# A change to a kernel

A Trainium2 kernel in Tile. Each change is traced through the code before it is run; then its result is given, and at the end why.

## The inputs

From the reference program:

~~~python
D_MODEL = 1024
BATCH = 1
SEQ = 512
DEPTH = 2
DEC_BATCH = 1
DEC_SEQ = 32
PAST_LEN = 1024
CHUNK = 64
Q_BLOCK = 128
GMLP_CHUNK = 128
D_A = D_MODEL // 4
N_A_HEADS = 4
A_HEAD = D_A // N_A_HEADS
D_B = D_MODEL // 2
N_B_HEADS = 8
V_DIM = D_B // N_B_HEADS
NOPE_DIM = 64
ROPE_DIM = 32
Q_LORA = 384
KV_LORA = 256
ROPE_THETA = 10000.0
ATTN_SCALE = (NOPE_DIM + ROPE_DIM) ** -0.5
D_C = D_MODEL // 4
N_C_BLOCKS = 4
C_HEAD = D_C // N_C_BLOCKS
LRU_CONV = 4
LRU_C = 8.0
D_MIX = D_A + D_B + D_C
IN_SPLITS = (D_A, D_A, Q_LORA, KV_LORA, ROPE_DIM, D_C, D_C)
D_IN = sum(IN_SPLITS)
D_FF = 2816
FFN_CONV = 3
ALPHA = (2.0 * DEPTH) ** 0.25
BETA = (8.0 * DEPTH) ** -0.25
LN_EPS = 1e-5
RMS_EPS = 1e-6
kernel_name = "hymba_style_gmlp_mla_rglru_streaming_step"
~~~

The reference program's inputs, by name, type and shape:

~~~text
x_prompt: float32 [1, 512, 1024]
x_sample: float32 [1, 32, 1024]
cache_kv_latent: float32 [2, 1, 1024, 256]
cache_k_rope: float32 [2, 1, 1024, 32]
state_lru_h: float32 [2, 1, 256]
state_lru_conv: float32 [2, 1, 3, 256]
state_ffn_conv: float32 [2, 1, 2, 5632]
ln1_g: float32 [2, 1024]
ln1_b: float32 [2, 1024]
ln2_g: float32 [2, 1024]
ln2_b: float32 [2, 1024]
w_in: float32 [2, 1024, 1696]
w_o: float32 [2, 1024, 1024]
gmlp_w_s: float32 [2, 4, 128, 128]
gmlp_b_s: float32 [2, 4, 128]
mla_q_norm_g: float32 [2, 384]
mla_w_uq: float32 [2, 384, 768]
mla_kv_norm_g: float32 [2, 256]
mla_w_uk: float32 [2, 256, 8, 64]
mla_w_uv: float32 [2, 256, 8, 64]
lru_conv_w: float32 [2, 4, 256]
lru_conv_b: float32 [2, 256]
lru_w_r: float32 [2, 4, 64, 64]
lru_b_r: float32 [2, 256]
lru_w_i: float32 [2, 4, 64, 64]
lru_b_i: float32 [2, 256]
lru_lam: float32 [2, 256]
ffn_w_up: float32 [2, 1024, 5632]
ffn_conv_w: float32 [2, 3, 5632]
ffn_conv_b: float32 [2, 5632]
ffn_w_down: float32 [2, 2816, 1024]
~~~

## The kernel

This version passes the check below. Parts that the changes do not touch are left out, as marked.

~~~python
from contextlib import ExitStack
import concourse.bass as bass
import concourse.tile as tile
from concourse import mybir
from concourse._compat import with_exitstack
F32 = mybir.dt.float32
F32R = mybir.dt.float32r
BF16 = mybir.dt.bfloat16
AF = mybir.ActivationFunctionType
ALU = mybir.AluOpType
AX = mybir.AxisListType
DEPTH = 2
D = 1024
SEQ = 512
DEC = 32
PAST = 1024
W = 548
HW = 274
S0 = 516
PG = 552
D_FF = 2816
# ... lines 22 to 25 left out
SCALE = 96 ** -0.5
# ... lines 27 to 33 left out
C_BS = 59
NVA = 63
C_NG1 = 63
C_NG2 = 71
F_W = 0
F_B = 132
F_ST = 176
NVF = 264
@with_exitstack
def trunk_kernel(ctx: ExitStack, tc: tile.TileContext, i, o, k):
    nc = tc.nc
    pool = ctx.enter_context(tc.tile_pool(name="sb", bufs=1))
    psum = ctx.enter_context(tc.tile_pool(name="ps", bufs=1, space=bass.MemoryType.PSUM))
    dram = ctx.enter_context(tc.tile_pool(name="dr", bufs=1, space=bass.MemoryType.DRAM))
    BUFS = dict(pg=28, pt=12, kb=8, pp=6, wr=3, wh=5, wl=5)
    def page(name, dt=F32, tag="pg"):
        return pool.tile([128, PG], dt, tag=tag, name=name, bufs=BUFS[tag])
    def bank(name, tag="ps"):
        return psum.tile([128, 512], F32, tag=tag, name=name, bufs={"ps": 5, "ss": 3}[tag])
    def const(shape, dt, name, bufs=1):
        return pool.tile(shape, dt, tag=name, name=name, bufs=bufs)
    def act(out, in_, func=AF.Copy, **kw):
        nc.scalar.activation(out=out, in_=in_, func=func, **kw)
    def tt(out, a, b, op, e=None):
        (e or nc.vector).tensor_tensor(out=out, in0=a, in1=b, op=op)
    def stt(out, a, s, b, op0, op1):
        nc.vector.scalar_tensor_tensor(out=out, in0=a, scalar=s, in1=b, op0=op0, op1=op1)
    def tsc(out, a, s1, s2, op0, op1=None, e=None):
        if op1 is None:
            (e or nc.vector).tensor_scalar(out=out, in0=a, scalar1=s1, scalar2=None, op0=op0)
        else:
            (e or nc.vector).tensor_scalar(out=out, in0=a, scalar1=s1, scalar2=s2, op0=op0, op1=op1)
    def split(hi, lo, src):
        act(hi, src)
        tt(lo, src, hi.bitcast(F32), ALU.subtract)
    def mm3(ps, lh, ll, rh, rl, start, stop):
        nc.tensor.matmul(ps, lh, rh, start=start, stop=False)
        nc.tensor.matmul(ps, lh, rl, start=False, stop=False)
        nc.tensor.matmul(ps, ll, rh, start=False, stop=stop)
    def load_w(src, kk, cols, name):
        wr = pool.tile([128, kk, cols], F32, tag="wr", name=name + "r", bufs=BUFS["wr"])
        nc.sync.dma_start(out=wr, in_=src)
        return wr
    def split_w(wr, kk, cols, name):
        wh = pool.tile([128, kk, cols], F32R, tag="wh", name=name + "h", bufs=BUFS["wh"])
        wl = pool.tile([128, kk, cols], F32R, tag="wl", name=name + "l", bufs=BUFS["wl"])
        split(wh, wl, wr)
        return wh, wl
    def weights(src, kk, cols, name):
        return split_w(load_w(src, kk, cols, name), kk, cols, name)
# ... lines 84 to 90 left out
    trim = const([128, 128], F32, "trim")
    nc.sync.dma_start(out=trim, in_=k["tri"])
    ropeq = const([128, 2, W], F32, "ropeq")
    nc.sync.dma_start(out=ropeq, in_=k["ropeq"])
    ropek = const([128, 2, 5, 32], F32, "ropek")
    nc.sync.dma_start(out=ropek, in_=k["ropek"])
    ones = const([128, 128], F32, "ones")
    nc.vector.memset(ones, 1.0)
    mrow = const([1, 128], BF16, "mrow")
    nc.vector.memset(mrow[:, 0:64], 1.0)
# ... lines 101 to 110 stand in the diff
    X = [[const([128, W], F32R, f"x{s}{m}") for m in range(8)] for s in ("h", "l")]
    XH, XL = X
    xd = [dram.tile([8, 128, W], F32, tag=f"xd{l}", name=f"xd{l}") for l in range(DEPTH)]
    def vec_stage(l):
        va = const([128, NVA + 16], F32, "va", 2)
        vf = const([128, NVF], F32, "vf", 1)
        kvg = const([128, 256], F32, "kvg", 1)
        nc.sync.dma_start(out=kvg, in_=i["mla_kv_norm_g"][l].rearrange("(o d) -> o d", o=1).to_broadcast([128, 256]))
        st = page("vst", tag="pp")
        ra = st[0:NVA, 0:128]
        r0 = 0
# ... lines 122 to 126 left out
        for nm in ("ln1_g", "ln1_b", "ln2_g", "ln2_b", "mla_q_norm_g"):
            put(i[nm][l].rearrange("(r p) -> r p", p=128))
        put(i["lru_conv_w"][l].rearrange("j (r p) -> (j r) p", p=128))
        for nm in ("lru_conv_b", "lru_b_r", "lru_b_i", "lru_lam"):
# ... lines 131 to 140 left out
        sp = const([128, 12], F32, "sp", 2)
# ... lines 142 to 147 left out
        nc.vector.reciprocal(out=sp[:, 6:8], in_=sp[:, 6:8])
# ... lines 149 to 157 left out
        st2 = page("vst2", tag="pp")
# ... lines 159 to 207 left out
    HV = (slice(0, HW), slice(HW, W))
    def col_weights(src, kk, name, kper=8):
        res = []
        for c in range(0, kk, kper):
            n = min(kper, kk - c)
            wh, wl = weights(src[128 * c:128 * (c + n)].rearrange("(k p) c -> p k c", p=128), n, 128, name)
            for j in range(n):
                res.append((wh, wl, j))
        return res
    def mms(ws, kts, hv, hook=None):
        bs = [bank("mm") for _ in ws]
        nk = len(kts)
        for j in range(nk):
            for b, w in zip(bs, ws):
                wh, wl, ci = w[j]
                rh, rl = kts[j]
                mm3(b[:, 0:HW], wh[:, ci, :], wl[:, ci, :], rh[:, HV[hv]], rl[:, HV[hv]], j == 0, j == nk - 1)
            if hook is not None and j == 2:
                hook()
        return [b[:, 0:HW] for b in bs]
# ... lines 228 to 236 stand in the diff
        sqs = [[page(f"sq{m}", tag="kb") for m in range(3)] for _ in range(2)]
        oc = const([128, 16], F32, "oc")
        def ev_xc(m, hv, ps):
            if hv == 0:
                act(xcb[m][:, 3:3 + HW], ps)
            else:
                act(xcb[m][:, 3 + HW:515], ps[:, 0:512 - HW])
                act(xcb[m][:, 518:550], ps[:, S0 - HW:HW])
        def ev_cq(m, hv, ps):
# ... lines 246 to 252 stand in the diff
        va, vf, kvg, sp4 = vecs[l] = vec_stage(l)
        for m in (1, 2):
            w = col_weights(win[:, 512 + 128 * m:640 + 128 * m], 8, f"wcq{m}")
            for hv in range(2):
# ... lines 257 to 263 stand in the diff
                nc.gpsimd.tensor_copy(out=x[:, 515 + j:516 + j], in_=va[:, C_CST + 2 * j + m:C_CST + 2 * j + m + 1])
            xc = page("xc", tag="pt")
            nc.gpsimd.memset(xc[:, 547:548], 0.0)
# ... lines 267 to 279 stand in the diff
            sq = [p[:, 0:HW] for p in sqs[hv]]
# ... lines 281 to 331 stand in the diff
            nc.vector.reciprocal(out=wq, in_=wq)
            act(r, r, AF.Sqrt, scale=4.0)
            tt(ig, ig, wq, ALU.mult)
            tt(ig, ig, r, ALU.mult)
            tsc(wq, wq, 2.0, -1.0, ALU.mult, ALU.add)
            hh = page("lh", tag="pt")
            nc.vector.tensor_tensor_scan(out=hh[:, 0:512], data0=wq[:, 0:512], data1=ig[:, 0:512], initial=0.0,
                                         op0=ALU.mult, op1=ALU.add)
# ... lines 340 to 346 left out
            tt(co[:, S0:W], hh[:, 515:547], co[:, S0:W], ALU.mult)
            cos_.append(co)
        for t in range(5):
            cs, n = tok(t)
            b = bank("kv")
            for j in range(8):
                wh, wl, ci = wkv[j]
                nc.tensor.matmul(b[0:n, 0:288], XH[j][:, cs], wh[:, ci, :], start=j == 0, stop=False)
# ... lines 355 to 363 stand in the diff
            act(junk[0:n, 0:256], b[0:n, 0:256], AF.Square, accum_out=sm[0:n, 0:1])
            tsc(sm[0:n, 1:2], sm[0:n, 0:1], 1.0 / 256, RMS_EPS, ALU.mult, ALU.add)
            rsqrt(sm[0:n, 2:3], sm[0:n, 1:2], sm[0:n, 3:4])
            stt(lat[0:n], b[0:n, 0:256], sm[0:n, 2:3], kvg[0:n], ALU.mult, ALU.mult)
            kr = krp[:, 96 * t:96 * t + 96]
            rt = const([128, 32], F32, "krt", 2)
            cosk, sink = ropek[0:n, 0, t, :], ropek[0:n, 1, t, :]
            nc.gpsimd.memset(kr[0:n, 0:64], 0.0)
            tt(kr[0:n, 64:96], b[0:n, 256:288], cosk, ALU.mult)
            tt(rt[0:n, 0:16], b[0:n, 272:288], sink[:, 0:16], ALU.mult)
            tt(rt[0:n, 16:32], b[0:n, 256:272], sink[:, 16:32], ALU.mult)
            tt(kr[0:n, 64:96], kr[0:n, 64:96], rt[0:n], ALU.add)
            if t < 4:
                nc.sync.dma_start(out=o[2][l, 0, 128 * t:128 * t + 128], in_=lat)
                nc.sync.dma_start(out=o[3][l, 0, 128 * t:128 * t + 128], in_=kr[:, 64:96])
            else:
# ... lines 380 to 387 stand in the diff
                for t in range(4):
                    transpose(b[:, 128 * t:128 * t + 128], lts[t][:, 128 * c:128 * c + 128])
                split(ckh[c][:, 0:512], ckl[c][:, 0:512], b)
# ... lines 391 to 482 stand in the diff
            gs = slice(128 * (pr % 2), 128 * (pr % 2) + 128)
            for hv in range(2):
# ... lines 485 to 543 stand in the diff
                for t in range(4):
                    c0 = 256 * (t % 2) + 128 * c
                    transpose(b[:, 128 * t:128 * t + 128], ga[t // 2][:, c0:c0 + 128])
                transpose(b2[:, 32 * c:32 * c + 32], ga[2][0:DEC, 128 * c:128 * c + 128])
                split(XH[c][:, 0:512], XL[c][:, 0:512], b)
                split(XH[c][:, S0:W], XL[c][:, S0:W], b2[:, 32 * c:32 * c + 32])
            b = bank("ocT")
            transpose(b[0:16, 0:128], oc)
            ocT = const([16, 128], F32, "ocT")
            act(ocT, b[0:16, 0:128])
            nc.sync.dma_start(out=o[4][l, 0].rearrange("(r p) -> r p", p=128), in_=ocT[0:2])
# ... lines 555 to 672 stand in the diff
            nc.vector.tensor_reduce(out=s[:, 3:4], in_=s[:, 0:3], axis=AX.X, op=ALU.max, negate=True)
            act(sp[g][0][:, 0:512], sp[g][0][:, 0:512], AF.Exp, bias=s[:, 3:4], accum_out=s[:, 5:6])
            act(sp[g][1][:, 0:544], sp[g][1][:, 0:544], AF.Exp, bias=s[:, 3:4], accum_out=s[:, 6:7])
            tt(s[:, 7:8], s[:, 5:6], s[:, 6:7], ALU.add)
# ... lines 677 to 687 stand in the diff
                    for g in range(2):
# ... lines 689 to 721 stand in the diff
                split(XH[2 + pr][rs, S0:W], XL[2 + pr][rs, S0:W], b[rs, 64 * pr + 32 * j:64 * pr + 32 * j + 32])
    class LN:
        def __init__(self, xT, first_op, va, cg, cb, cng, spill, final):
            self.x, self.op, self.va, self.cg, self.cb, self.cng = xT, first_op, va, cg, cb, cng
            self.st = [None, None]
            self.spill = spill
            self.final = final
        def evac(self, m, hv, ps):
# ... lines 730 to 778 left out
        def stats(self, hv):
# ... lines 780 to 784 left out
            mu, v, rs, t = s, q, c, page("lnt", tag="kb")[:, 0:HW]
# ... lines 786 to 791 left out
        def apply(self, hv):
            va = self.va
            mu, rs, _ = self.st[hv]
# ... lines 795 to 812 left out
    def proj_ln(wsrc, kts, ln, name, kper, ns, pre):
# ... lines 814 to 821 left out
        for hv in range(2):
            ps = mms([w], kts, hv)[0]
# ... lines 824 to 834 left out
        for j in range(ns):
            ps = mms([ws[j]], kts, 1)[0]
# ... lines 837 to 840 left out
        def hook():
# ... lines 842 to 844 left out
    def wo_stage(l, va, pre):
# ... lines 846 to 855 left out
        nxt, hook = proj_ln(lambda m: i["w_o"][l, :, 128 * m:128 * m + 128], kts, ln, "wo", 8, 3, pre)
        return xT, nxt, hook
    def up_w(l, i_, s):
        c0 = D_FF * s + 128 * i_
# ... lines 860 to 942 left out
        win = i["w_in"][l]
        return [col_weights(win[:, c:c + 128], 8, f"win{c}") for c in (1184, 1312, 512)]
    vecs = {}
    nxt, hook = [], None
# ... lines 947 to 949 left out
        va, vf, kvg, sp4 = vecs[l]
        xT, nxt, hook = wo_stage(l, va, lambda: [up_w(l, 0, 0), up_w(l, 0, 1), up_w(l, 1, 0)])
        nxt, hook = ffn(l, va, vf, xT, nxt, hook, (lambda: pre_in(l + 1)) if l + 1 < DEPTH else None)
# ... lines 953 to 977 left out
    ropeq = np.stack([np.tile(cos2.T, (4, 1)), np.tile(sin2.T, (4, 1))], 1) * f(SCALE)
    ropek = np.zeros((128, 2, 5, 32), f)
    for t in range(5):
        p0, n = (128 * t, 128) if t < 4 else (S0, DEC)
# ... lines 982 to 984 left out
    return dict(ident=np.eye(128, dtype=f), tri=tri, ropeq=np.ascontiguousarray(ropeq, f), ropek=ropek)
def kernel(**inputs):
# ... lines 987 to 1000 left out
    for n, shape in enumerate(_OUTS):
        outs.append(nc.dram_tensor(f"out_{n}_dram", shape, F32, kind="ExternalOutput").ap())
# ... lines 1003 to 1006 left out
~~~

## The check

Each version is built for the chip and then run in the instruction-level simulator with its race detector on. The run must end, and the outputs must be finite and agree with the reference within bounds. A version can fail by a data race, a semaphore race, a deadlock, NaN or inf, wrong values, a read of memory that it has not written, or a refusal by the build. The simulator fills memory that was never written with NaN and refuses most reads of bytes that still belong to an earlier tile. Tile gives a tile its slot at its first write; tiles of one tag take their slots in the order in which the code first writes them, while other ready work may be reordered; a deadlock over slots is found when the kernel is built.

## Change 1, to the kernel above

~~~diff
--- before.py
+++ after.py
@@ -101,10 +101,9 @@
     nc.vector.memset(mrow[:, 64:128], 0.0)
     mcol = const([1, 64], BF16, "mcol")
     nc.vector.memset(mcol, -1e30)
-    QS = [const([128, 4, 64], F32R, f"QS{j}") for j in range(2)]
-    QR = [const([32, 8, 32], F32R, f"QR{j}") for j in range(2)]
-    for j in range(2):
-        nc.vector.memset(QS[j].bitcast(F32), 0.0)
+    QS = const([128, 4, 64], F32, "QS")
+    QR = const([32, 8, 32], F32, "QR")
+    nc.vector.memset(QS, 0.0)
     def transpose(out, in_):
         p = in_.shape[0]
         nc.tensor.transpose(out, in_, ident[0:p, 0:p])
@@ -228,9 +227,10 @@
     KX = [(XH[m], XL[m]) for m in range(8)]
     def tok(t):
         return (slice(128 * t, 128 * t + 128), 128) if t < 4 else (slice(S0, W), DEC)
+    def mm1(ps, a, b, start=True, stop=True):
+        nc.tensor.matmul(ps, a, b, start=start, stop=stop)
     def mixer(l, pre, hook):
         win = i["w_in"][l]
-        wx = pre
         xcb = [page(f"xcb{m}") for m in range(2)]
         gate = [page(f"gate{m}") for m in range(2)]
         cq = [page(f"cq{m}") for m in range(3)]
@@ -246,7 +246,7 @@
             act(cq[m][:, HV[hv]], ps)
             act(sqs[hv][m][:, 0:HW], ps, AF.Square)
         for hv in range(2):
-            ps = mms(wx, KX, hv, hook if hv == 0 else None)
+            ps = mms(pre, KX, hv, hook if hv == 0 else None)
             ev_xc(0, hv, ps[0])
             ev_xc(1, hv, ps[1])
             ev_cq(0, hv, ps[2])
@@ -257,7 +257,7 @@
                 ev_cq(m, hv, mms([w], KX, hv)[0])
         lru = []
         nc.vector.memset(oc, 0.0)
-        for m in range(2):
+        def lru_conv(m):
             x = xcb[m]
             nc.gpsimd.memset(x[:, 0:3], 0.0)
             for j in range(3):
@@ -267,13 +267,7 @@
             act(xc[:, 0:547], x[:, 0:547], AF.Identity, scale=va[:, C_CW + m:C_CW + m + 1], bias=va[:, C_CB + m:C_CB + m + 1])
             for j in range(1, 4):
                 stt(xc[:, 0:547], x[:, j:j + 547], va[:, C_CW + 2 * j + m:C_CW + 2 * j + m + 1], xc[:, 0:547], ALU.mult, ALU.add)
-            xh, xl = page("xch", F32R, "pt"), page("xcl", F32R, "pt")
-            split(xh[:, 0:W], xl[:, 0:W], xc[:, 0:W])
-            lru.append((xc, xh, xl))
-        for m in range(2):
-            w = col_weights(win[:, 1440 + 128 * m:1568 + 128 * m], 8, f"wga{m}")
-            for hv in range(2):
-                act(gate[m][:, HV[hv]], mms([w], KX, hv)[0], AF.Gelu_apprx_tanh)
+            lru.append(xc)
         cqh = [page(f"cqh{m}", F32R) for m in range(3)]
         cql = [page(f"cql{m}", F32R) for m in range(3)]
         def rms_a(hv):
@@ -281,51 +275,46 @@
             tt(sq[0], sq[0], sq[1], ALU.add)
             tt(sq[0], sq[0], sq[2], ALU.add)
             b = bank("rms")
-            nc.tensor.matmul(b[:, 0:HW], ones, sq[0], start=True, stop=True)
+            mm1(b[:, 0:HW], ones, sq[0])
             tsc(sq[1], b[:, 0:HW], 1.0 / 384, RMS_EPS, ALU.mult, ALU.add)
             rsqrt(sq[0], sq[1], sq[2])
             for m in range(3):
                 stt(cq[m][:, HV[hv]], cq[m][:, HV[hv]], va[:, C_QG + m:C_QG + m + 1], sq[0], ALU.mult, ALU.mult)
                 split(cqh[m][:, HV[hv]], cql[m][:, HV[hv]], cq[m][:, HV[hv]])
-        rms_a(0)
-        rms_a(1)
         wkv = []
         for c, n in ((0, 3), (3, 3), (6, 2)):
             wh, wl = weights(win[128 * c:128 * (c + n), 896:1184].rearrange("(k p) c -> p k c", p=128), n, 288, f"wkv{c}")
             wkv += [(wh, wl, j) for j in range(n)]
         ckh = [page(f"ckh{c}", F32R) for c in range(2)]
         ckl = [page(f"ckl{c}", F32R) for c in range(2)]
-        krh, krl = page("krh", F32R), page("krl", F32R)
+        krT = page("krT")
         lats = [page(f"lat{j}") for j in range(3)]
         lts = [lats[t // 2][:, 256 * (t % 2):256 * (t % 2) + 256] for t in range(5)]
         krs = []
-        krp = page("krp", tag="kb")
-        gw = []
+        krp = page("krp", tag="pp")
+        gw = page("gw", tag="pt")
+        gwv = gw[:, 0:512].rearrange("p (g m c) -> p g m c", g=2, m=2)
+        nc.gpsimd.memset(gw[:, 0:512], 0.0)
         for g, nm in enumerate(("lru_w_r", "lru_w_i")):
-            wr = pool.tile([128, 2, 128], F32, tag="wr", name=nm, bufs=BUFS["wr"])
-            nc.gpsimd.memset(wr, 0.0)
             for n in range(4):
                 r0 = 64 * (n % 2)
-                nc.sync.dma_start(out=wr[r0:r0 + 64, n // 2, r0:r0 + 64], in_=i[nm][l, n])
-            gw.append(split_w(wr, 2, 128, nm))
+                nc.sync.dma_start(out=gwv[r0:r0 + 64, g, n // 2, r0:r0 + 64], in_=i[nm][l, n])
         rgs = [[page("rg", tag="pt") for _ in range(2)] for _ in range(2)]
         def lru_gates(m):
-            xc, xh, xl = lru[m]
             for g in range(2):
                 for hv in range(2):
                     b = bank("gt")
-                    mm3(b[:, 0:HW], gw[g][0][:, m, :], gw[g][1][:, m, :], xh[:, HV[hv]], xl[:, HV[hv]], True, True)
+                    mm1(b[:, 0:HW], gwv[:, g, m, :], lru[m][:, HV[hv]])
                     cb = (C_BR, C_BI)[g] + m
                     act(rgs[m][g][:, HV[hv]], b[:, 0:HW], AF.Sigmoid, bias=va[:, cb:cb + 1])
         cos_ = []
         def lru_rest(m):
             x = xcb[m]
-            xc = lru[m][0]
+            xc = lru[m]
             r, ig = rgs[m][0][:, 0:W], rgs[m][1][:, 0:W]
             for j in range(3):
                 nc.gpsimd.tensor_copy(out=oc[:, 4 + 2 * j + m:5 + 2 * j + m], in_=x[:, 512 + j:513 + j])
                 nc.gpsimd.tensor_copy(out=oc[:, 10 + 2 * j + m:11 + 2 * j + m], in_=x[:, 547 + j:548 + j])
-            act(r, r, AF.Tanh, scale=sp4[:, m:m + 1])
             tt(ig, ig, xc[:, 0:W], ALU.mult)
             wq = page("lw", tag="pt")[:, 0:W]
             tsc(wq, r, 1.0, None, ALU.add)
@@ -355,9 +344,11 @@
                 nc.tensor.matmul(b[0:n, 0:288], XL[j][:, cs], wh[:, ci, :], start=False, stop=False)
                 nc.tensor.matmul(b[0:n, 0:288], XH[j][:, cs], wl[:, ci, :], start=False, stop=j == 7)
             if t == 0:
-                lru_gates(0)
-            if t == 2:
-                lru_gates(1)
+                rms_a(0)
+            if t == 1:
+                rms_a(1)
+            if t in (2, 3):
+                lru_conv(t - 2)
             lat = lts[t]
             junk = page("sqj", tag="pp")
             sm = const([128, 8], F32, "smk", 3)
@@ -380,8 +371,7 @@
                 nc.sync.dma_start(out=o[7][l, 0], in_=lat[0:n])
                 nc.sync.dma_start(out=o[8][l, 0], in_=kr[0:n, 64:96])
             krs.append(kr)
-        csT = const([128, 2, 96], F32R, "csT")
-        csn = const([DEC, 2, 256], F32R, "csn")
+        csT = const([128, 96], F32, "csT")
         def kv_post():
             for c in range(2):
                 b = bank("ckT")
@@ -391,92 +381,60 @@
             b = bank("krT")
             for t in range(4):
                 transpose(b[0:96, 128 * t:128 * t + 128], krs[t])
-            split(krh[64:96, 0:512], krl[64:96, 0:512], b[64:96])
+            act(krT[64:96, 0:512], b[64:96])
             b = bank("csT")
             for c in range(2):
                 transpose(b[:, 32 * c:32 * c + 32], lts[4][0:DEC, 128 * c:128 * c + 128])
             transpose(b[0:32, 64:96], krs[4][0:DEC, 64:96])
-            split(csT[:, 0, 0:64], csT[:, 1, 0:64], b[:, 0:64])
-            split(csT[0:32, 0, 64:96], csT[0:32, 1, 64:96], b[0:32, 64:96])
-            split(csn[:, 0], csn[:, 1], lts[4][0:DEC])
-        wsn = pool.tile([128, 4, 128], F32, tag="wr", name="wsn", bufs=BUFS["wr"])
-        nc.sync.dma_start(out=wsn, in_=i["gmlp_w_s"][l].rearrange("h i j -> i h j"))
-        wst = page("wst", tag="pp")
-        wsh, wsl = page("wsh", F32R, "kb"), page("wsl", F32R, "kb")
-        def ws_post():
-            b = bank("wsT")
-            for h in range(4):
-                transpose(b[:, 128 * h:128 * h + 128], wsn[:, h, :])
-            tt(wst[:, 0:512].rearrange("p (h c) -> p h c", h=4), b.rearrange("p (h c) -> p h c", h=4),
-               trim.rearrange("p (o c) -> p o c", o=1).to_broadcast([128, 4, 128]), ALU.mult)
-            split(wsh[:, 0:512], wsl[:, 0:512], wst[:, 0:512])
-        wuv = []
-        for c in range(4):
-            wh, wl = weights(win[256 * c:256 * c + 256, 0:512].rearrange("(k p) c -> p k c", p=128), 2, 512, f"wuv{c}")
-            wuv += [(wh, wl, 0), (wh, wl, 1)]
-        guv = []
-        vH = [page("vH", F32R, "kb") for _ in range(2)]
-        vL = [page("vL", F32R, "kb") for _ in range(2)]
-        vs = page("vs", F32R, "kb")
-        for t in range(5):
-            cs, n = tok(t)
-            b = bank("uv")
-            for j in range(8):
-                wh, wl, ci = wuv[j]
-                nc.tensor.matmul(b[0:n], XH[j][:, cs], wh[:, ci, :], start=j == 0, stop=False)
-                nc.tensor.matmul(b[0:n], XL[j][:, cs], wh[:, ci, :], start=False, stop=False)
-                nc.tensor.matmul(b[0:n], XH[j][:, cs], wl[:, ci, :], start=False, stop=j == 7)
-            g = page(f"guv{t}")
-            act(g[0:n, 0:512], b[0:n], AF.Gelu_apprx_tanh)
-            guv.append(g)
-            if t < 4:
-                cc = slice(256 * (t % 2), 256 * (t % 2) + 256)
-                split(vH[t // 2][:, cc], vL[t // 2][:, cc], g[:, 256:512])
-            else:
-                split(vs[0:DEC, 0:256], vs[0:DEC, 256:512], g[0:DEC, 256:512])
-                nc.sync.dma_start(out=o[9][l, 0], in_=g[0:DEC, 256:512])
-            if t == 0:
-                kv_post()
-                lru_rest(0)
-            if t == 1:
-                ws_post()
-            if t == 2:
-                lru_rest(1)
-        ukr = load_w(i["mla_w_uk"][l].rearrange("(c p) h d -> p c (h d)", p=128), 2, 512, "wuk")
-        ukTh = [page(f"ukTh{c}", F32R, "pt") for c in range(2)]
-        ukTl = [page(f"ukTl{c}", F32R, "pt") for c in range(2)]
-        for c in range(2):
-            b = bank("ukT")
-            for pr in range(4):
-                transpose(b[:, 128 * pr:128 * pr + 128], ukr[:, c, 128 * pr:128 * pr + 128])
-            split(ukTh[c][:, 0:512], ukTl[c][:, 0:512], b)
-        for m in range(2):
-            split(XH[6 + m], XL[6 + m], cos_[m][:, 0:W])
+            act(csT[:, 0:64], b[:, 0:64])
+            act(csT[0:32, 64:96], b[0:32, 64:96])
+        ukr, uvr = [[page(f"{nm}{c}") for c in range(2)] for nm in ("ukr", "uvr")]
+        for nm, tl in (("mla_w_uk", ukr), ("mla_w_uv", uvr)):
+            for c in range(2):
+                nc.sync.dma_start(out=tl[c][:, 0:512], in_=i[nm][l, 128 * c:128 * c + 128].rearrange("p h d -> p (h d)"))
         uqs = i["mla_w_uq"][l].rearrange("(k p) (h d) -> p k h d", p=128, h=8)
         def uq_chunk(h0, nh, d0, nd, name):
             wr = pool.tile([128, 3, 256], F32, tag="wr", name=name + "r", bufs=BUFS["wr"])
             for kk in range(3):
                 nc.sync.dma_start(out=wr[:, kk, :].rearrange("p (h d) -> p h d", h=nh), in_=uqs[:, kk, h0:h0 + nh, d0:d0 + nd])
             return split_w(wr, 3, 256, name)
-        qh = [page(f"qh{h}", F32R) for h in range(8)]
-        ql = [page(f"ql{h}", F32R) for h in range(8)]
         wrope = uq_chunk(0, 8, 64, 32, "wuqr")
+        for m in range(2):
+            w = col_weights(win[:, 1440 + 128 * m:1568 + 128 * m], 8, f"wga{m}")
+            for hv in range(2):
+                act(gate[m][:, HV[hv]], mms([w], KX, hv)[0], AF.Gelu_apprx_tanh)
+            if m == 0:
+                kv_post()
+                lru_gates(0)
+            else:
+                lru_gates(1)
+        for m in range(2):
+            r = rgs[m][0][:, 0:W]
+            act(r, r, AF.Tanh, scale=sp4[:, m:m + 1])
         wnope = [uq_chunk(4 * g, 4, 0, 64, f"wuqn{g}") for g in range(2)]
-        rhl = []
+        qT = [page(f"q{h}") for h in range(8)]
+        rq = []
         for g in range(2):
-            rh, rl = page("rqh", F32R, "pt"), page("rql", F32R, "pt")
+            r1 = page("rq", tag="pp")
             for hv in range(2):
                 b = bank("qr")
                 gs = slice(128 * g, 128 * g + 128)
                 for j in range(3):
                     mm3(b[:, 0:HW], wrope[0][:, j, gs], wrope[1][:, j, gs], cqh[j][:, HV[hv]], cql[j][:, HV[hv]], j == 0, j == 2)
-                sh, r1 = page("qsh", tag="pp"), page("qr1", tag="pp")
+                sh = page("qsh", tag="pp")
+                rr = r1[:, HV[hv]]
                 nc.vector.stream_shuffle(sh[:, 0:HW], b[:, 0:HW], [(x + 16) % 32 for x in range(32)])
-                tt(r1[:, 0:HW], b[:, 0:HW], ropeq[:, 0, HV[hv]], ALU.mult)
+                tt(rr, b[:, 0:HW], ropeq[:, 0, HV[hv]], ALU.mult)
                 tt(sh[:, 0:HW], sh[:, 0:HW], ropeq[:, 1, HV[hv]], ALU.mult)
-                tt(r1[:, 0:HW], r1[:, 0:HW], sh[:, 0:HW], ALU.add)
-                split(rh[:, HV[hv]], rl[:, HV[hv]], r1[:, 0:HW])
-            rhl.append((rh, rl))
+                tt(rr, rr, sh[:, 0:HW], ALU.add)
+            rq.append(r1)
+        def ukT_post():
+            for c in range(2):
+                b = bank("ukT")
+                for pr in range(4):
+                    transpose(b[:, 128 * pr:128 * pr + 128], ukr[c][:, 128 * pr:128 * pr + 128])
+                act(ukT[c][:, 0:512], b)
+        ukT = [page(f"ukT{c}", tag="pt") for c in range(2)]
         for pr in range(4):
             e, od = 2 * pr, 2 * pr + 1
             wn = wnope[pr // 2]
@@ -485,59 +443,154 @@
                 b = bank("qn")
                 for j in range(3):
                     mm3(b[:, 0:HW], wn[0][:, j, gs], wn[1][:, j, gs], cqh[j][:, HV[hv]], cql[j][:, HV[hv]], j == 0, j == 2)
-                act(qh[e][:, HV[hv]], b[:, 0:HW], scale=SCALE)
-                stt(ql[e][:, HV[hv]], b[:, 0:HW], SCALE, qh[e][:, HV[hv]].bitcast(F32), ALU.mult, ALU.subtract)
-            for j, q in enumerate((qh, ql)):
-                nc.gpsimd.tensor_copy(out=QS[j][0:64, pr, 0:32], in_=q[e][0:64, S0:W].bitcast(F32))
-                nc.gpsimd.tensor_copy(out=QS[j][64:128, pr, 32:64], in_=q[e][64:128, S0:W].bitcast(F32))
-                nc.sync.dma_start(out=q[od][0:64, 0:W].bitcast(F32), in_=q[e][64:128, 0:W].bitcast(F32))
-                r = rhl[pr // 2][j]
-                for h in (e, od):
-                    p0 = 32 * (h % 4)
-                    nc.sync.dma_start(out=q[h][64:96, 0:W].bitcast(F32), in_=r[p0:p0 + 32, 0:W].bitcast(F32))
-                    nc.sync.dma_start(out=QR[j][:, h, :].bitcast(F32), in_=r[p0:p0 + 32, S0:W].bitcast(F32))
-        ukh, ukl = split_w(ukr, 2, 512, "wuk")
-        uvh, uvl = weights(i["mla_w_uv"][l].rearrange("(c p) h d -> p c (h d)", p=128), 2, 512, "wuvv")
+                act(qT[e][:, HV[hv]], b[:, 0:HW], scale=SCALE)
+            nc.gpsimd.tensor_copy(out=QS[0:64, pr, 0:32], in_=qT[e][0:64, S0:W])
+            nc.gpsimd.tensor_copy(out=QS[64:128, pr, 32:64], in_=qT[e][64:128, S0:W])
+            nc.sync.dma_start(out=qT[od][0:64, 0:W], in_=qT[e][64:128, 0:W])
+            r = rq[pr // 2]
+            for h in (e, od):
+                p0 = 32 * (h % 4)
+                nc.sync.dma_start(out=qT[h][64:96, 0:W], in_=r[p0:p0 + 32, 0:W])
+                nc.sync.dma_start(out=QR[:, h, :], in_=r[p0:p0 + 32, S0:W])
+            if pr == 0:
+                ukT_post()
+        def wtile(nm, tag):
+            return pool.tile([128, 2, 512], F32R, tag=tag, name=nm, bufs=BUFS[tag])
+        ukh, ukl, uvh, uvl = wtile("ukh", "wh"), wtile("ukl", "wl"), wtile("uvh", "wh"), wtile("uvl", "wl")
+        for h_, l_, r_ in ((ukh, ukl, ukr), (uvh, uvl, uvr)):
+            for c in range(2):
+                split(h_[:, c, :], l_[:, c, :], r_[c][:, 0:512])
         def k_pair(pr):
-            kh = [page("kh", F32R, "kb") for _ in range(2)]
-            kl = [page("kl", F32R, "kb") for _ in range(2)]
+            kk = [page("k", tag="kb") for _ in range(2)]
             b = bank("kn")
             for c in range(2):
                 cs = slice(128 * pr, 128 * pr + 128)
                 mm3(b, ukh[:, c, cs], ukl[:, c, cs], ckh[c][:, 0:512], ckl[c][:, 0:512], c == 0, c == 1)
-            split(kh[0][:, 0:512], kl[0][:, 0:512], b)
-            for t_, r in ((kh, krh), (kl, krl)):
-                nc.sync.dma_start(out=t_[1][0:64, 0:512].bitcast(F32), in_=t_[0][64:128, 0:512].bitcast(F32))
-                for j in range(2):
-                    nc.sync.dma_start(out=t_[j][64:96, 0:512].bitcast(F32), in_=r[64:96, 0:512].bitcast(F32))
-            return kh, kl
-        ga = [page(f"ga{j}", tag="pt") for j in range(3)]
-        for h in range(4):
-            b = bank("gs")
-            wc = slice(128 * h, 128 * h + 128)
-            bs = va[:, C_BS + h:C_BS + h + 1]
-            for tp in range(2):
-                pv = b[:, 128 * tp:128 * tp + 128].rearrange("p (n d) -> p n d", n=2)
-                v3 = [v[tp][:, 0:512].rearrange("p (n d) -> p n d", n=2)[:, :, 64 * h:64 * h + 64] for v in (vH, vL)]
-                mm3(pv, wsh[:, wc], wsl[:, wc], v3[0], v3[1], True, True)
-                for t in range(2):
-                    c0 = 256 * t + 64 * h
-                    stt(ga[tp][:, c0:c0 + 64], pv[:, t, :], bs, guv[2 * tp + t][:, 64 * h:64 * h + 64], ALU.add, ALU.mult)
-            ps2 = b[0:DEC, 256:320]
-            mm3(ps2, wsh[0:DEC, 128 * h:128 * h + 32], wsl[0:DEC, 128 * h:128 * h + 32],
-                vs[0:DEC, 64 * h:64 * h + 64], vs[0:DEC, 256 + 64 * h:320 + 64 * h], True, True)
-            stt(ga[2][0:DEC, 64 * h:64 * h + 64], ps2, bs[0:DEC], guv[4][0:DEC, 64 * h:64 * h + 64], ALU.add, ALU.mult)
-        ps_s = sample_scores(l, ukTh, ukTl, csT)
-        vph = [pool.tile([128, 2, 512], F32R, tag="wh", name=f"vph{j}", bufs=BUFS["wh"]) for j in range(2)]
-        vpl = [pool.tile([128, 2, 512], F32R, tag="wl", name=f"vpl{j}", bufs=BUFS["wl"]) for j in range(2)]
-        for t in range(4):
+            act(kk[0][:, 0:512], b)
+            nc.sync.dma_start(out=kk[1][0:64, 0:512], in_=kk[0][64:128, 0:512])
+            for j in range(2):
+                nc.sync.dma_start(out=kk[j][64:96, 0:512], in_=krT[64:96, 0:512])
+            return kk
+        ks = {0: k_pair(0)}
+        vp = [page(f"vp{t}") for t in range(4)]
+        def v_tile(t):
             b = bank("vp")
             cs = slice(128 * t, 128 * t + 128)
             for c in range(2):
                 mm3(b, ckh[c][:, cs], ckl[c][:, cs], uvh[:, c, :], uvl[:, c, :], c == 0, c == 1)
-            split(vph[t // 2][:, t % 2, :], vpl[t // 2][:, t % 2, :], b)
-        ks = {0: k_pair(0)}
-        def gm_post():
+            nc.vector.tensor_copy(out=vp[t][:, 0:512], in_=b)
+        wst = page("wst", tag="kb")
+        wsn = pool.tile([128, 4, 128], F32, tag="wr", name="wsn", bufs=BUFS["wr"])
+        nc.sync.dma_start(out=wsn, in_=i["gmlp_w_s"][l].rearrange("h i j -> i h j"))
+        def ws_post():
+            b = bank("wsT")
+            for h in range(4):
+                transpose(b[:, 128 * h:128 * h + 128], wsn[:, h, :])
+            tt(wst[:, 0:512].rearrange("p (h c) -> p h c", h=4), b.rearrange("p (h c) -> p h c", h=4),
+               trim.rearrange("p (o c) -> p o c", o=1).to_broadcast([128, 4, 128]), ALU.mult)
+        ss = sample_scores(l, ukT, csT)
+        sp = next(ss)
+        def st1(h):
+            kk = ks[h // 2][h % 2]
+            pn = []
+            p01 = page("p01", tag="pp")
+            for qb in range(4):
+                n = 128 * qb + 128
+                b = bank("s", "ss")
+                cs = slice(128 * qb, 128 * qb + 128)
+                mm1(b[:, 0:n], qT[h][0:96, cs], kk[0:96, 0:n], True, False)
+                mm1(b[:, n - 64:n], mrow, mcol, False, True)
+                sm = const([128, 4], F32, "sma", 6)
+                nc.vector.tensor_reduce(out=sm[:, 0:1], in_=b[:, 0:n], axis=AX.X, op=ALU.max, negate=True)
+                p = (p01[:, 0:128], p01[:, 128:384])[qb] if qb < 2 else page("p", tag="pp")[:, 0:n]
+                act(p, b[:, 0:n], AF.Exp, bias=sm[:, 0:1], accum_out=sm[:, 2:3])
+                nc.vector.reciprocal(out=sm[:, 3:4], in_=sm[:, 2:3])
+                tsc(p, p, sm[:, 3:4], None, ALU.mult)
+                pn.append(p)
+            return pn
+        ovs = {}
+        def st2(h, pn):
+            pr, j = h // 2, h % 2
+            if j == 1:
+                ovs[pr] = bank("ov")
+            ov = ovs[pr]
+            pts = [page("pt0", tag="pt"), page("pt1", tag="pt"), page("pt2", tag="pt")]
+            pend = []
+            def pv(kt, ph):
+                if j == 1:
+                    mm1(ov[:, 128 * kt:512], vp[kt][:, 128 * pr:128 * pr + 128], ph, kt == 0, kt == 3)
+                else:
+                    mm1(ov[0:64, 128 * kt:512], vp[kt][:, 128 * pr:128 * pr + 64], ph, kt == 0, kt == 3)
+            for kt in range(4):
+                n = 512 - 128 * kt
+                b = bank("pT")
+                for qb in range(kt, 4):
+                    transpose(b[:, 128 * (qb - kt):128 * (qb - kt) + 128], pn[qb][:, 128 * kt:128 * kt + 128])
+                c0 = 256 if kt == 3 else 0
+                ph = pts[min(kt, 2)][:, c0:c0 + n]
+                act(ph, b[:, 0:n])
+                pend.append((kt, ph))
+                if kt >= 1:
+                    pv(*pend.pop(0))
+            yield
+            pv(*pend.pop(0))
+            if j == 0:
+                split(XH[2 + pr][:, 0:512], XL[2 + pr][:, 0:512], ov)
+        order = [1, 0, 3, 2, 5, 4, 7, 6]
+        pns = {}
+        wuv = []
+        for c in range(4):
+            wh, wl = weights(win[256 * c:256 * c + 256, 0:512].rearrange("(k p) c -> p k c", p=128), 2, 512, f"wuv{c}")
+            wuv += [(wh, wl, 0), (wh, wl, 1)]
+        guv = [page(f"guv{t}") for t in range(5)]
+        def uv_tile(t):
+            cs, n = tok(t)
+            b = bank("uv")
+            for j in range(8):
+                wh, wl, ci = wuv[j]
+                nc.tensor.matmul(b[0:n], XH[j][:, cs], wh[:, ci, :], start=j == 0, stop=False)
+                nc.tensor.matmul(b[0:n], XL[j][:, cs], wh[:, ci, :], start=False, stop=False)
+                nc.tensor.matmul(b[0:n], XH[j][:, cs], wl[:, ci, :], start=False, stop=j == 7)
+            act(guv[t][0:n, 0:512], b[0:n], AF.Gelu_apprx_tanh)
+            if t == 4:
+                nc.sync.dma_start(out=o[9][l, 0], in_=guv[4][0:DEC, 256:512])
+        uv_tile(0)
+        next(ss)
+        uv_tile(1)
+        next(ss)
+        v_tile(0)
+        v_tile(1)
+        uv_tile(2)
+        next(ss, None)
+        pns[1] = st1(1)
+        v_tile(2)
+        v_tile(3)
+        uv_tile(3)
+        ks[1] = k_pair(1)
+        pns[0] = st1(0)
+        uv_tile(4)
+        ws_post()
+        for m in range(2):
+            lru_rest(m)
+            split(XH[6 + m], XL[6 + m], cos_[m][:, 0:W])
+        ga = [page(f"ga{j}", tag="pt") for j in range(3)]
+        def gmlp():
+            for h in range(4):
+                b = bank("gs")
+                wc = slice(128 * h, 128 * h + 128)
+                bs = va[:, C_BS + h:C_BS + h + 1]
+                hc = slice(64 * h, 64 * h + 64)
+                for t in range(4):
+                    pv = b[:, 64 * t:64 * t + 64]
+                    mm1(pv, wst[:, wc], guv[t][:, 256 + 64 * h:320 + 64 * h])
+                ps2 = b[0:DEC, 256:320]
+                mm1(ps2, wst[0:DEC, 128 * h:128 * h + 32], guv[4][0:DEC, 256 + 64 * h:320 + 64 * h])
+                for t in range(4):
+                    c0 = 256 * (t % 2) + 64 * h
+                    stt(ga[t // 2][:, c0:c0 + 64], b[:, 64 * t:64 * t + 64], bs, guv[t][:, hc], ALU.add, ALU.mult)
+                stt(ga[2][0:DEC, hc], ps2, bs[0:DEC], guv[4][0:DEC, hc], ALU.add, ALU.mult)
+                if h % 2:
+                    yield
             b2 = bank("gsT")
             for c in range(2):
                 b = bank("gaT")
@@ -555,118 +608,75 @@
             nc.sync.dma_start(out=o[10][l, 0].rearrange("(r p) -> r p", p=128), in_=ocT[2:4])
             nc.sync.dma_start(out=o[5][l, 0].rearrange("j (r p) -> (j r) p", p=128), in_=ocT[4:10])
             nc.sync.dma_start(out=o[11][l, 0].rearrange("j (r p) -> (j r) p", p=128), in_=ocT[10:16])
-        def st1(h):
-            kh, kl = ks[h // 2]
-            j = h % 2
-            pn = []
-            p01 = page("p01", tag="pp")
-            for qb in range(4):
-                n = 128 * qb + 128
-                b = bank("s", "ss")
-                cs = slice(128 * qb, 128 * qb + 128)
-                mm3(b[:, 0:n], qh[h][0:96, cs], ql[h][0:96, cs], kh[j][0:96, 0:n], kl[j][0:96, 0:n], True, False)
-                nc.tensor.matmul(b[:, n - 64:n], mrow, mcol, start=False, stop=True)
-                sm = const([128, 4], F32, "sma", 6)
-                nc.vector.tensor_reduce(out=sm[:, 0:1], in_=b[:, 0:n], axis=AX.X, op=ALU.max, negate=True)
-                p = (p01[:, 0:128], p01[:, 128:384])[qb] if qb < 2 else page("p", tag="pp")[:, 0:n]
-                act(p, b[:, 0:n], AF.Exp, bias=sm[:, 0:1], accum_out=sm[:, 2:3])
-                nc.vector.reciprocal(out=sm[:, 3:4], in_=sm[:, 2:3])
-                tsc(p, p, sm[:, 3:4], None, ALU.mult)
-                pn.append(p)
-            return pn
-        def st2(h, pn):
-            pr, j = h // 2, h % 2
-            ov = bank("ov")
-            pts = [(page("pth0", F32R, "pt"), page("ptl0", F32R, "pt")), (page("pth1", F32R, "pt"), page("ptl1", F32R, "pt")),
-                   (page("pth2", F32R, "pt"), page("ptl2", F32R, "pt"))]
-            pend = []
-            def pv(kt, ph, pl):
-                vc = slice(128 * pr, 128 * pr + 128)
-                mm3(ov[:, 128 * kt:512], vph[kt // 2][:, kt % 2, vc], vpl[kt // 2][:, kt % 2, vc], ph, pl, kt == 0, kt == 3)
-            for kt in range(4):
-                n = 512 - 128 * kt
-                b = bank("pT")
-                for qb in range(kt, 4):
-                    transpose(b[:, 128 * (qb - kt):128 * (qb - kt) + 128], pn[qb][:, 128 * kt:128 * kt + 128])
-                ph, pl = pts[min(kt, 2)]
-                c0 = 256 if kt == 3 else 0
-                split(ph[:, c0:c0 + n], pl[:, c0:c0 + n], b[:, 0:n])
-                pend.append((kt, ph[:, c0:c0 + n], pl[:, c0:c0 + n]))
-                if kt >= 1:
-                    pv(*pend.pop(0))
-            yield
-            pv(*pend.pop(0))
-            rs = slice(64 * j, 64 * j + 64)
-            split(XH[2 + pr][rs, 0:512], XL[2 + pr][rs, 0:512], ov[rs])
-        so = sample_out(l, ps_s, uvh, uvl, csn)
-        pns = {0: st1(0)}
+        gm = gmlp()
+        so = sample_out(l, sp, uvr, lts[4])
         tail = None
-        for h in range(8):
-            if h % 2 == 0 and h + 2 < 8:
-                ks[h // 2 + 1] = k_pair(h // 2 + 1)
-            if h + 1 < 8:
-                pns[h + 1] = st1(h + 1)
+        for n_, h in enumerate(order):
+            if n_ % 2 == 0 and n_ >= 2 and n_ + 2 < 8:
+                ks[n_ // 2 + 1] = k_pair(n_ // 2 + 1)
+            if n_ + 2 < 8:
+                pns[order[n_ + 2]] = st1(order[n_ + 2])
             if tail is not None:
                 next(tail, None)
             tail = st2(h, pns.pop(h))
             next(tail)
-            if h == 0:
-                gm_post()
-            if h >= 2:
+            if n_ < 3:
+                next(gm, None)
+            else:
                 next(so, None)
         next(tail, None)
         for _ in so:
             pass
-    def sample_scores(l, ukTh, ukTl, csT):
-        b = bank("ql")
-        for c in range(2):
-            for pr in range(4):
-                cs = slice(128 * pr, 128 * pr + 128)
-                mm3(b[:, 256 * c + 64 * pr:256 * c + 64 * pr + 64], ukTh[c][:, cs], ukTl[c][:, cs],
-                    QS[0][:, pr, :], QS[1][:, pr, :], True, True)
-        qlh, qll = page("qlh", F32R, "pt"), page("qll", F32R, "pt")
-        split(qlh[:, 0:512], qll[:, 0:512], b)
+    def sample_scores(l, ukT, csT):
         raw = []
         for j in range(2):
             r = pool.tile([128, 4, 256], F32, tag="wr", name=f"cr{j}", bufs=BUFS["wr"])
             nc.sync.dma_start(out=r, in_=i["cache_kv_latent"][l, 0, 512 * j:512 * j + 512].rearrange("(t p) c -> p t c", p=128))
             raw.append(r)
-        rk = pool.tile([128, 8, 32], F32, tag="wr", name="crk", bufs=BUFS["wr"])
-        nc.sync.dma_start(out=rk, in_=i["cache_k_rope"][l, 0].rearrange("(t p) c -> p t c", p=128))
+        rk = page("crk", tag="kb")
+        rkv = rk[:, 0:256].rearrange("p (t c) -> p t c", t=8)
+        nc.sync.dma_start(out=rkv, in_=i["cache_k_rope"][l, 0].rearrange("(t p) c -> p t c", p=128))
         sp = [[page(f"sp{g}{j}") for j in range(2)] for g in range(2)]
-        cT = [[None] * 2 for _ in range(2)]
-        kT = [None] * 2
+        yield sp
+        b = bank("ql")
+        for c in range(2):
+            for pr in range(4):
+                cs = slice(128 * pr, 128 * pr + 128)
+                mm1(b[:, 256 * c + 64 * pr:256 * c + 64 * pr + 64], ukT[c][:, cs], QS[:, pr, :])
+        ql = page("ql", tag="pt")
+        act(ql[:, 0:512], b)
         sm = [const([128, 12], F32, "sms", 2) for _ in range(2)]
-        qr = [[QR[a][:, 4 * g:4 * g + 4, :].rearrange("p h t -> p (h t)") for a in range(2)] for g in range(2)]
+        qr = [QR[:, 4 * g:4 * g + 4, :].rearrange("p h t -> p (h t)") for g in range(2)]
         for j in range(2):
+            cT = []
             for c in range(2):
                 b = bank("cT")
                 for t in range(4):
                     transpose(b[:, 128 * t:128 * t + 128], raw[j][:, t, 128 * c:128 * c + 128])
-                ch, cl = page("cTh", F32R, "pt"), page("cTl", F32R, "pt")
-                split(ch[:, 0:512], cl[:, 0:512], b)
-                cT[j][c] = (ch, cl)
+                ch = page("cT", tag="pt")
+                act(ch[:, 0:512], b)
+                cT.append(ch)
             b = bank("kT")
             for t in range(4):
-                transpose(b[0:32, 128 * t:128 * t + 128], rk[:, 4 * j + t, :])
-            ch, cl = page("kTh", F32R, "pt"), page("kTl", F32R, "pt")
-            split(ch[0:32, 0:512], cl[0:32, 0:512], b[0:32])
-            kT[j] = (ch, cl)
+                transpose(b[0:32, 128 * t:128 * t + 128], rkv[:, 4 * j + t, :])
+            kT = page("kT", tag="pt")
+            nc.vector.tensor_copy(out=kT[0:32, 0:512], in_=b[0:32])
             for g in range(2):
                 b = bank("sc")
                 for c in range(2):
                     cs = slice(256 * c + 128 * g, 256 * c + 128 * g + 128)
-                    mm3(b, qlh[:, cs], qll[:, cs], cT[j][c][0][:, 0:512], cT[j][c][1][:, 0:512], c == 0, False)
-                mm3(b, qr[g][0], qr[g][1], kT[j][0][0:32, 0:512], kT[j][1][0:32, 0:512], False, True)
+                    mm1(b, ql[:, cs], cT[c][:, 0:512], c == 0, False)
+                mm1(b, qr[g], kT[0:32, 0:512], False, True)
                 act(sp[g][j][:, 0:512], b)
                 nc.vector.tensor_reduce(out=sm[g][:, j:j + 1], in_=b, axis=AX.X, op=ALU.max)
+            yield
         b = bank("sc2")
         for g in range(2):
             pv = b[:, 64 * g:64 * g + 32]
             for c in range(2):
                 cs = slice(256 * c + 128 * g, 256 * c + 128 * g + 128)
-                mm3(pv, qlh[:, cs], qll[:, cs], csT[:, 0, 32 * c:32 * c + 32], csT[:, 1, 32 * c:32 * c + 32], c == 0, False)
-            mm3(pv, qr[g][0], qr[g][1], csT[0:32, 0, 64:96], csT[0:32, 1, 64:96], False, True)
+                mm1(pv, ql[:, cs], csT[:, 32 * c:32 * c + 32], c == 0, False)
+            mm1(pv, qr[g], csT[0:32, 64:96], False, True)
             s = sm[g]
             act(sp[g][1][:, 512:544], pv)
             nc.vector.tensor_reduce(out=s[:, 2:3], in_=pv, axis=AX.X, op=ALU.max)
@@ -677,11 +687,11 @@
             nc.vector.reciprocal(out=s[:, 8:9], in_=s[:, 7:8])
             tsc(sp[g][0][:, 0:512], sp[g][0][:, 0:512], s[:, 8:9], None, ALU.mult)
             tsc(sp[g][1][:, 0:544], sp[g][1][:, 0:544], s[:, 8:9], None, ALU.mult)
-        return sp
-    def sample_out(l, sp, uvh, uvl, csn):
+    def sample_out(l, sp, uvr, csn):
         ol = None
         for j in range(2):
-            ch, cl = weights(i["cache_kv_latent"][l, 0, 512 * j:512 * j + 512].rearrange("(t p) c -> p t c", p=128), 4, 256, f"cn{j}")
+            cn = pool.tile([128, 4, 256], F32, tag="wr", name=f"cn{j}", bufs=BUFS["wr"])
+            nc.sync.dma_start(out=cn, in_=i["cache_kv_latent"][l, 0, 512 * j:512 * j + 512].rearrange("(t p) c -> p t c", p=128))
             for t2 in range(2):
                 b = bank("spT")
                 for t in range(2):
@@ -689,33 +699,31 @@
                         c0 = 256 * t + 128 * g
                         k0 = 128 * (2 * t2 + t)
                         transpose(b[:, c0:c0 + 128], sp[g][j][:, k0:k0 + 128])
-                ph, pl = page("sph", F32R), page("spl", F32R)
-                split(ph[:, 0:512], pl[:, 0:512], b)
+                ph = page("sph", tag="kb")
+                act(ph[:, 0:512], b)
                 yield
                 if ol is None:
                     ol = bank("ol")
                 for t in range(2):
                     for c in range(2):
-                        mm3(ol[:, 256 * c:256 * c + 256], ch[:, 2 * t2 + t, 128 * c:128 * c + 128], cl[:, 2 * t2 + t, 128 * c:128 * c + 128],
-                            ph[:, 256 * t:256 * t + 256], pl[:, 256 * t:256 * t + 256], j == 0 and t2 == 0 and t == 0 and c == 0, False)
+                        mm1(ol[:, 256 * c:256 * c + 256], cn[:, 2 * t2 + t, 128 * c:128 * c + 128],
+                            ph[:, 256 * t:256 * t + 256], j == 0 and t2 == 0 and t == 0 and c == 0, False)
         b = bank("spT2")
         for g in range(2):
             transpose(b[0:32, 128 * g:128 * g + 128], sp[g][1][:, 512:544])
-        ph, pl = page("sph", F32R), page("spl", F32R)
-        split(ph[0:32, 0:256], pl[0:32, 0:256], b[0:32, 0:256])
+        ph = page("sph", tag="kb")
+        act(ph[0:32, 0:256], b[0:32, 0:256])
         yield
-        oh, olo = page("olh", F32R), page("oll", F32R)
         for c in range(2):
-            mm3(ol[:, 256 * c:256 * c + 256], csn[:, 0, 128 * c:128 * c + 128], csn[:, 1, 128 * c:128 * c + 128],
-                ph[0:32, 0:256], pl[0:32, 0:256], False, c == 1)
-        split(oh[:, 0:512], olo[:, 0:512], ol)
+            mm1(ol[:, 256 * c:256 * c + 256], csn[0:DEC, 128 * c:128 * c + 128], ph[0:32, 0:256], False, c == 1)
+        oh = page("olh", tag="kb")
+        act(oh[:, 0:512], ol)
         yield
         b = bank("so")
         for pr in range(4):
             for c in range(2):
                 cs = slice(128 * pr, 128 * pr + 128)
-                os = slice(256 * c + 64 * pr, 256 * c + 64 * pr + 64)
-                mm3(b[:, 64 * pr:64 * pr + 64], uvh[:, c, cs], uvl[:, c, cs], oh[:, os], olo[:, os], c == 0, c == 1)
+                mm1(b[:, 64 * pr:64 * pr + 64], uvr[c][:, cs], oh[:, 256 * c + 64 * pr:256 * c + 64 * pr + 64], c == 0, c == 1)
         for pr in range(4):
             for j in range(2):
                 rs = slice(64 * j, 64 * j + 64)
~~~

### Trace

1. Hunks in order.
- QS and QR become single F32 tiles; `mm1` is added.
- `lru_conv` moves into the kv loop.
- `krT` is a `pg` page, `krp` moves to `pp`, and `gw` is a `pt` page.
- `csT` is F32; `ukr` and `uvr` are `pg` pages.
- The gate matmuls and `lru_gates` move later, behind the kv loop; `kv_post` and the Tanh move earlier.
- `qT`, `rq` (`pp`), `ukT` (`pt`), `k` (`kb`) and `vp` (`pg`) are single pages.
- `ov` is shared by a head pair, in order 1,0,3,2.
- The `wuv` weights, `uv_tile`, `lru_rest` and `gmlp` move later.
- `sample_scores` is a generator; the sample path is plain fp32 on `wr`, `kb`, `pt`.

2. Do the `wh`/`wl` slots (5 each) suffice after the move of `wuv`? The first writes in code order are wkv0, wkv3, wkv6, wuqr, wga0, wga1, wuqn0, wuqn1, ukh, uvh, wuv0..wuv3.
- wuqr takes a slot before wga0 and is read in the `qr` loop. The wkv tiles die with the kv loop, so that stretch holds at most wuqr, wga, wuqn0, wuqn1. It fits.
- `split(h_[:, c, :], ...)` then writes ukh and uvh, and the four `weights(..., f"wuv{c}")` calls follow. Every `uv_tile` reads all four, since `wuv[j]` runs j = 0..7, and `uv_tile(4)` is the last reader.
- The set ukh, uvh, wuv0..3 is six tiles for five slots. wuv3 needs ukh or uvh released, or `uv_tile(0)` cannot finish.

3. When can ukh die? Its readers are `k_pair(0)`, `k_pair(1)`, and in the main loop `k_pair(2)` at n_ = 2 and `k_pair(3)` at n_ = 4. `k_pair` writes two `kb` pages each; that tail depends on attention progress, so ukh is long-lived.

4. When can uvh die? After the split its only readers are `mm3(b, ckh[c][:, cs], ckl[c][:, cs], uvh[:, c, :], uvl[:, c, :], ...)` in `v_tile(0..3)`; `sample_out` now takes `uvr`. The data inputs of `v_tile` are ckh, ckl, uvh and uvl, none derived from `uv_tile`. With free reordering the four `v_tile` calls could run first and free uvh for wuv3. The question is whether tag order forbids it.
- `bank("vp")` and `bank("uv")` both use the default tag `ps`, and tiles of one tag are first written in code order.
- The code order is `uv_tile(0)`, `next(ss)`, `uv_tile(1)`, `next(ss)`, `v_tile(0)`, `v_tile(1)`, `uv_tile(2)`, the last `next(ss, None)`, `st1(1)`, `v_tile(2)`, `v_tile(3)`.
- The first write of a `uv` bank is the j = 0 matmul, which needs only wuv0. So the banks of `uv_tile(0)`, `(1)` and `(2)` can be opened and then stall at j = 6, which reads wuv3.
- Before `v_tile(3)` can write its bank, those three banks are open and held. That is 3 of the 5 `ps` slots; the other two must carry ql, cT, kT, sc, sc2 and vp in turn.

5. Can two free banks carry that work? `ql`, each `cT`, `kT`, each `sc`, `sc2` and each `vp` is opened, evacuated and released alone: `sc` reads only SBUF pages, and `vp` is copied to `vp[t]`. One bank at a time is enough, so PSUM slots alone do not close the cycle. The SBUF destinations must be checked too.

6. The `pg` order. `vp[t]` and `guv[t]` are both `page(...)` with tag `pg`. `guv[0]` is first written by `act(guv[t][0:n, 0:512], b[0:n], AF.Gelu_apprx_tanh)` at the end of `uv_tile(0)`. `vp[0]` is first written by `nc.vector.tensor_copy(out=vp[t][:, 0:512], in_=b)` in `v_tile(0)`, later in the code. The `sp` pages, written by `act(sp[g][j][:, 0:512], b)`, are `pg` as well and also come after `guv[0]`.
- By tag order none of these evacuations can happen before `guv[0]` is written, and `guv[0]` needs wuv3.
- Step 5 therefore overstated the freedom. After uv0, ql, cT, cT and kT pass through, the two `sc` banks of j = 0 fill and cannot be released, as their `act` into `sp` stands behind `guv[0]`.
- The count is then uv0, sc, sc, uv1: four banks. The second `next(ss)` cycles cT, cT, kT through the fifth, and its first `sc` takes it and stays. The next `sc` bank has no slot, and every `vp` bank comes after it in `ps` order.
- The cycle is: wuv3 needs a `wh` slot; the slot needs uvh released; that needs the matmuls of `v_tile(0..3)`; those need `ps` banks; the banks need `sp` and `guv` written; those need `guv[0]`; `guv[0]` needs wuv3.

7. Is ukh a way out? `k_pair(1)` opens `bank("kn")` with tag `ps`, after `uv_tile(3)` in code order, and `k_pair(3)` much later. Both stand behind the same full banks. wuv0..2 are held by the unfinished `uv_tile` calls. Are ukh and uvh really of this tag? `wtile("ukh", "wh")` and `wtile("uvh", "wh")` pass `bufs=BUFS[tag]`, and `BUFS` has `wh=5`, untouched by the diff. The earlier code ran all five uv tiles before `split_w(ukr, ...)`, so the four wuv tiles never overlapped with two long-lived ones. The same six-for-five count holds for `wl`. No holder can release.

8. The `pg` count, 28 slots, at the `sp` writes: xcb 2, gate 2, ckh/ckl 4, krT 1, lats up to 3 (lat2 lives to `sample_out`, the others die after `kv_post`), ukr 2 (dead after the split and `ukT_post`), uvr 2, qT 8. The long-lived part is 2+2+4+1+1+2+8 = 20. Adding sp 4, vp 4 and guv 5 gives 33 before `lru_rest`. Only q1 and q0 can die by `st1`, and xcb and gate by `lru_rest`, whose left-out lines 340 to 346 hide the tag of `co`. This is a second likely shortage of slots, of the same kind.

9. The `pp` count, 6 slots: `st1(1)` writes p01, p, p, `st1(0)` three more, and at n_ = 0 `st1(order[2])` asks for three further pages before `st2(1)` in the code. `st2(1)` uses `ps` and `pt` only, so it could be reordered ahead and free its pages. This one stays open, not certain.

10. The remaining new accesses.
- `qT[e]` is written on 128 partitions; rows 64:128 are read by the QS copy and the DMA to `qT[od]` before the DMA overwrites 64:96, and Tile tracks that order.
- `kk[1]` has rows 0:64 and 64:96 written by DMA, and `st1` reads 0:96. Covered.
- `gw` is cleared by `nc.gpsimd.memset(gw[:, 0:512], 0.0)` before its block DMAs.
- `ov`: head 1 writes 128 partitions, then head 0 starts with `kt == 0` on `ov[0:64]`. The Trainium skill, PSUM — Partial Sum Buffer, states that a first matmul clears written-bits only on the quadrants it writes and leaves data alone, so rows 64:128 keep head 1's result.
- `ukT` is assigned before `ukT_post()` is called; `mrow` and `mcol` are bf16 in a group with fp32 matmuls, each matmul having operands of one dtype.
- `rk` as a `kb` page holds 256 of 552 columns.
- Sizes: ukh is 2×512×4 = 4096 bytes, equal to a wuv tile, so no tag grows; QS, QR and csT shrink.

11. Weighing. No space refusal or illegal operand follows from the printed lines. The slot cycle of steps 2, 6 and 7 holds on every schedule that keeps tag order, and it arises in the first layer. The `pg` excess of step 8 points the same way. Such a cycle is found when the kernel is built, before any value, NaN or race could appear. The forecast is a deadlock over the `wh`/`wl` slots.

Verdict before the run: it deadlocks (chance of passing: 4 in 100).

### Result

The version deadlocked.

~~~text
DeadlockException: Deadlock detected!
Tile oc_7734 (needed by I-8139, InstMemset from kernel.py::259) is waiting for a slot of tag 'oc' (without tag= or offset=, a tile's tag is its name) of pool 'sb' (bufs=1); all of that tag's slots are held by oc_286.
Tile wuv0r_1386 (needed by I-1387, InstDMACopy from kernel.py::75) is waiting for a slot of tag 'wr' of pool 'sb' (bufs=3); all of that tag's slots are held by cr0_1376, cr1_1378, wsn_1374.
If the tiles on a line above must be live at the same time, raise bufs= for their tag or give some of them another tag.
  line 1011, in kernel: with _tile.TileContext(nc) as tc:
~~~

## Trying a fix

Tag `wr` has three slots, held by `cr0_1376`, `cr1_1378` and `wsn_1374`; `wuv0r_1386` waits. `ws_post` frees `wsn`, but its bank follows those of `uv_tile`, which needs `wuv0`. The `cT` transposes that free `cr0` and `cr1` also follow `uv_tile(0)` in tag `ps`. The late `ws_post()` call closes the cycle; `oc_7734`, behind `oc_286`, is a consequence. Steps 2 to 8 name further shortages: `ukh`, `uvh` and four `wuv` tiles want six of five `wh` and `wl` slots, and `pg` is overfull. The repair must free `wsn` and `uvh` before the `wuv` loads, and lower both page counts. Running `ws_post`, `v_tile` and `lru_rest` earlier needs no data from `uv_tile`; `sp` then fits in `pt`.

~~~diff
--- before.py
+++ after.py
@@ -489,4 +489,9 @@
             tt(wst[:, 0:512].rearrange("p (h c) -> p h c", h=4), b.rearrange("p (h c) -> p h c", h=4),
                trim.rearrange("p (o c) -> p o c", o=1).to_broadcast([128, 4, 128]), ALU.mult)
+        ws_post()
+        for t in range(4):
+            v_tile(t)
+        for m in range(2):
+            lru_rest(m)
         ss = sample_scores(l, ukT, csT)
         sp = next(ss)
@@ -559,18 +564,12 @@
         uv_tile(1)
         next(ss)
-        v_tile(0)
-        v_tile(1)
         uv_tile(2)
         next(ss, None)
         pns[1] = st1(1)
-        v_tile(2)
-        v_tile(3)
         uv_tile(3)
         ks[1] = k_pair(1)
         pns[0] = st1(0)
         uv_tile(4)
-        ws_post()
         for m in range(2):
-            lru_rest(m)
             split(XH[6 + m], XL[6 + m], cos_[m][:, 0:W])
         ga = [page(f"ga{j}", tag="pt") for j in range(3)]
@@ -637,5 +636,5 @@
         rkv = rk[:, 0:256].rearrange("p (t c) -> p t c", t=8)
         nc.sync.dma_start(out=rkv, in_=i["cache_k_rope"][l, 0].rearrange("(t p) c -> p t c", p=128))
-        sp = [[page(f"sp{g}{j}") for j in range(2)] for g in range(2)]
+        sp = [[page(f"sp{g}{j}", tag="pt") for j in range(2)] for g in range(2)]
         yield sp
         b = bank("ql")
~~~

At the `wuv` loads `wr` holds `cr0`, `cr1` and one transient, and `wh` holds `ukh` plus four. With `xcb` released, `pg` peaks near 27 of 28. `pt` peaks near 11 during `lru_rest` and 10 in the attention loop. The six `pp` slots rely on `st2(1)` passing the blocked `st1(3)`, which their separate tags permit. The left-out tail of `lru_rest` and the unrun numerics are the remaining risks; a pass is likelier than not. Chance of passing: 77 in 100.

The patched version passed the check.

The pass confirms that no slot cycle is left and that values hold; the version was not run on a chip. The patch cures the fault for the check, but gives up interleaving `v_tile` with the uv tiles in code order; `lru_rest` already stood after `uv_tile(4)` in the change and now stands before the uv tiles. No run tested the `v_tile` or `sp` hunk alone. "The repair must free `wsn`" is too strong: loading `cr0` and `cr1` later would also leave `wr` slots. That `uvh` must be freed and the page counts lowered is likewise stronger than shown: more `wh` and `wl` slots would also meet the six-for-five count, and no run showed that `pg` was short. `lru_rest`'s independence and page counts rest partly on left-out lines.

## Why change 1 failed

The deciding rule is the check's, that tiles of one tag are first written in code order; and a slot frees only after its tile's last use, here a read by the transposes. A staging tile whose reader writes a bank that comes later in `ps` order cannot give its slot to a load that an earlier bank needs for its first write. Before the change `wsn` was in `wr` too, but `ws_post()` ran at `t == 1`, and the cache loads of `sample_scores` came after all uv tiles. Two `wr` slots therefore stayed free for `wuv`.

On a chip. The build stops while the instructions are being ordered, so no program exists and nothing reaches a chip.

The trace in hindsight. The outcome was right, the first cause different: the trace never counted `wr`, where the message stalls. Steps 6 and 7 decided it with the `wh`/`wl` cycle of step 2, whose six-for-five count holds; no run tested that cycle alone. Step 4's "can be opened and then stall at j = 6" and its three held banks, and step 6's passage of `ql`, `cT` and `kT` and its four banks, are false for this build, since `wuv0r` gets no slot and no uv bank opens. For the same reason step 7's "wuv0..2 are held by the unfinished `uv_tile` calls" is false. Step 8's sums, 20 and 33, add up, but its need for more slots was not tested alone; the patched version moves `sp` to `pt` and runs `lru_rest` earlier. Step 9's doubt is answered: the patched version keeps that `pp` order with six slots and passed.

To carry over. When a change moves loads earlier or their readers later, count live tiles for every shared tag, the staging tag `wr` included, and check whether each holder's reader sits behind a same-tag bank that needs the waiting tile.
